# A change to a kernel

A Trainium2 kernel in raw Bass for eight cores. Each change is traced through the code before it is run; then its result is given, and at the end why.

## The inputs

From the reference program:

~~~python
D_MODEL = 1024
BATCH = 8
SEQ = 2048
DEPTH = 4
D_MIX = D_MODEL
EPS = 1e-6
GLA_HEADS = 4
GLA_DV_TOTAL = D_MIX // 2
GLA_DK_TOTAL = GLA_DV_TOTAL // 2
GLA_DK = GLA_DK_TOTAL // GLA_HEADS
GLA_DV = GLA_DV_TOTAL // GLA_HEADS
GLA_LOW_RANK = 16
GLA_GATE_NORM = 16.0
GLA_CHUNK = 64
S5_WIDTH = D_MIX // 4
S5_GROUP = 16
S5_GROUPS = S5_WIDTH // S5_GROUP
S5_STATE = 64
S5_DT_MIN = 1e-3
S5_DT_MAX = 1e-1
RG_WIDTH = D_MIX // 4
RG_HEADS = 4
RG_HEAD_DIM = RG_WIDTH // RG_HEADS
RG_CONV = 4
RG_C = 8.0
D_FF = 2816
FFN_CONV = 3
IN_SIZES = (GLA_DK_TOTAL, GLA_DK_TOTAL, GLA_DV_TOTAL, GLA_DV_TOTAL, GLA_LOW_RANK, S5_WIDTH, RG_WIDTH, RG_WIDTH)
D_IN = 2 * GLA_DK_TOTAL + 2 * GLA_DV_TOTAL + GLA_LOW_RANK + S5_WIDTH + 2 * RG_WIDTH
def setup_inputs(seed: int = 0) -> dict:
    key = jax.random.key(seed)
    ks = jax.random.split(key, 32)
    f32 = jnp.float32
    L = DEPTH
    G, P = S5_GROUPS, S5_STATE
    def nrm(k, shape, scale):
        return scale * jax.random.normal(k, shape, f32)
    def gain(k, shape):
        return 1.0 + 0.02 * jax.random.normal(k, shape, f32)
    a0 = jax.random.uniform(ks[23], (L, RG_WIDTH), f32, 0.9, 0.999)
    return {
        "x": jax.random.normal(ks[0], (BATCH, SEQ, D_MODEL), f32),
        "attn_norm": gain(ks[1], (L, D_MODEL)),
        "w_in": nrm(ks[2], (L, D_MODEL, D_IN), D_MODEL ** -0.5),
        "gla_w_gk_up": nrm(ks[3], (L, GLA_LOW_RANK, GLA_DK_TOTAL), GLA_LOW_RANK ** -0.5),
        "gla_b_gk": nrm(ks[4], (L, GLA_DK_TOTAL), 0.1),
        "gla_norm": gain(ks[5], (L, GLA_DV)),
        "s5_lambda_re": -0.5 + nrm(ks[6], (L, G, P), 0.01),
        "s5_lambda_im": jnp.pi * jnp.arange(P, dtype=f32) + nrm(ks[7], (L, G, P), 0.01),
        "s5_log_dt": jax.random.uniform(ks[8], (L, G), f32, math.log(S5_DT_MIN), math.log(S5_DT_MAX)),
        "s5_b_re": nrm(ks[9], (L, G, P, S5_GROUP), (2 * S5_GROUP) ** -0.5),
        "s5_b_im": nrm(ks[10], (L, G, P, S5_GROUP), (2 * S5_GROUP) ** -0.5),
        "s5_c_re": nrm(ks[11], (L, G, S5_GROUP, P), (2 * P) ** -0.5),
        "s5_c_im": nrm(ks[12], (L, G, S5_GROUP, P), (2 * P) ** -0.5),
        "s5_d": nrm(ks[13], (L, S5_WIDTH), 1.0),
        "s5_w_glu": nrm(ks[14], (L, S5_WIDTH, S5_WIDTH), S5_WIDTH ** -0.5),
        "s5_b_glu": nrm(ks[15], (L, S5_WIDTH), 0.01),
        "s5_norm": gain(ks[16], (L, S5_WIDTH)),
        "rg_conv_w": nrm(ks[17], (L, RG_CONV, RG_WIDTH), RG_CONV ** -0.5),
        "rg_conv_b": nrm(ks[18], (L, RG_WIDTH), 0.01),
        "rg_w_a": nrm(ks[19], (L, RG_HEADS, RG_HEAD_DIM, RG_HEAD_DIM), RG_HEAD_DIM ** -0.5),
        "rg_b_a": nrm(ks[20], (L, RG_WIDTH), 0.01),
        "rg_w_x": nrm(ks[21], (L, RG_HEADS, RG_HEAD_DIM, RG_HEAD_DIM), RG_HEAD_DIM ** -0.5),
        "rg_b_x": nrm(ks[22], (L, RG_WIDTH), 0.01),
        "rg_lambda": jnp.log(a0) - jnp.log1p(-a0),
        "rg_norm": gain(ks[24], (L, RG_WIDTH)),
        "w_out": nrm(ks[25], (L, D_MIX, D_MODEL), D_MIX ** -0.5),
        "mlp_norm": gain(ks[26], (L, D_MODEL)),
        "w_up": nrm(ks[27], (L, D_MODEL, 2 * D_FF), D_MODEL ** -0.5),
        "mlp_conv_w": nrm(ks[28], (L, FFN_CONV, D_FF), FFN_CONV ** -0.5),
        "mlp_conv_b": nrm(ks[29], (L, D_FF), 0.01),
        "w_down": nrm(ks[30], (L, D_FF, D_MODEL), D_FF ** -0.5),
        "final_norm": gain(ks[31], (D_MODEL,)),
    }
~~~

## The kernel

This version passes the check below. Parts that the changes do not touch are left out, as marked.

~~~python
import contextlib
import math
import numpy as np
import concourse.bass as bass
import concourse.mybir as mybir
from concourse.bass_utils import run_bass_kernel_spmd
F32 = mybir.dt.float32
BF16 = mybir.dt.bfloat16
I32 = mybir.dt.int32
ALU = mybir.AluOpType
AF = mybir.ActivationFunctionType
DEPTH = 4
NT = 2048
TB = 512
NBB = 4
# ... lines 16 to 28 left out
class Steps:
    def __init__(self, handle, names):
        self.h = handle
        self.place = {n: i for i, n in enumerate(names)}
        assert len(self.place) == len(names)
        self.per = len(names)
        self.n = 0
    def at(self, blk, name):
        return blk * self.per + self.place[name] + 1
    def end(self, blk):
        return (blk + 1) * self.per
    def did(self, ins, blk, name):
        assert self.n + 1 == self.at(blk, name), (self.n, blk, name)
        ins.then_inc(self.h, 1)
        self.n += 1
# ... lines 44 to 51 left out
        self.depth, self.wide = depth, wide
# ... lines 53 to 59 left out
def build_program(nlayers=DEPTH):
# ... lines 61 to 73 left out
    win_d = dram("w_in", [DEPTH, 14, 128, 8, 128])
# ... lines 75 to 79 left out
    low = lambda name, shape: nc.dram_tensor(name, shape, BF16).ap()
    win_b = low("win_b", [DEPTH, 14, 128, 8, 128])
# ... lines 82 to 92 left out
    def alloc(name, shape, dt, at=None):
# ... lines 94 to 100 left out
    def A_(name, shape, dt):
        return alloc(name, shape, dt)[0]
    xb = [A_("xb%d" % i, [128, 8, TB], F32) for i in range(3)]
    AM = A_("AM", [128, 8, TB], BF16)
    AF_ = A_("AF", [128, 8, TB], BF16)
    interm = A_("interm", [128, NJ, TB], BF16)
# ... lines 107 to 111 left out
    wct = [A_("wct%d" % i, [128, 8, 128], BF16) for i in range(4)]
    qkg0 = cur[0]
    qT = A_("qT", [128, 2, TB], BF16)
    kT = A_("kT", [128, 2, TB], BF16)
    gT = A_("gT", [128, 4, TB], BF16)
# ... lines 117 to 120 left out
    uT = A_("uT", [128, 2, TB], BF16)
    PT, _ = alloc("PT", [128, 2, TB], BF16, at=ut0)
    rx = A_("rx", [128, 2, 3 + TB], F32)
    rg0 = (cur[0] + 31) // 32 * 32
    rgT = A_("rgT", [128, 2, TB], BF16)
# ... lines 126 to 130 left out
    W2, _ = alloc("W2", [128, 8, 64], F32, at=w20)
    U = A_("U", [128, 2, 2, 128], F32)
    xc0 = cur[0]
    XC = A_("XC", [128, 2, TB], F32)
    T1 = A_("T1", [128, TB], F32)
# ... lines 136 to 142 stand in the diff
    Ts = A_("Ts", [128, 8, 64], F32)
    s50 = cur[0]
    Gr = A_("Gr", [128, 8, 64], F32)
    Gi = A_("Gi", [128, 8, 64], F32)
    W1 = A_("W1", [128, 8, 64], F32)
    s5_end = cur[0]
    y2b, _ = alloc("y2b", [128, 2, TB], BF16, at=w20)
    YT = [Gr[:].rearrange("p a c -> p (a c)"), Gi[:].rearrange("p a c -> p (a c)")]
    W1f = W1[:].rearrange("p a c -> p (a c)")
    Rn = A_("Rn", [128, TB], F32)
    E5 = A_("E5", [128, 8, 9, 2, 32], BF16)
# ... lines 154 to 159 stand in the diff
    rgc = [A_("rgc%d" % i, [128, 16], F32) for i in range(2)]
    cst = A_("cst", [128, NCC], F32)
    identb = A_("identb", [128, 128], BF16)
    onesb = A_("onesb", [128, 128], BF16)
    segb = A_("segb", [128, TB], BF16)
# ... lines 165 to 173 left out
    gm = small[:, 0:16].rearrange("p (q n) -> p q n", n=8)
    gd = small[:, 16:34].rearrange("p (q n) -> p q n", n=9)
# ... lines 176 to 181 left out
    S = {}
# ... lines 183 to 185 left out
        S[name], o = alloc("su_" + name, shape, dt, at=o)
        assert o <= s5_end
    for n in ['dt', 'ar', 'th', 'nr', 'den', 'kr', 'ki', 'w8a', 'w8b']:
# ... lines 189 to 197 left out
    t2f = Lb[:].rearrange("p k t -> p (k t)")
    t2w = XC[:, 1, :].rearrange("p (a c) -> p a c", c=64)
    t1w = XC[:, 0, :].rearrange("p (a c) -> p a c", c=64)
    ps = nc.alloc_psum_tensor("ps", [128, 8, 512], F32)
    cmask = cst[:, CC_MASK:CC_MASK + 128]
    st = contextlib.ExitStack()
# ... lines 204 to 213 stand in the diff
    ip_pe = Steps(sem("ip_pe"), INT)
# ... lines 215 to 223 stand in the diff
                                   'o0', 'o1', 'o2', 'o3', 'o4', 'o5', ('y', 0), ('y', 1), ('gl', 0), ('gl', 1), ('n', 0), ('n', 1)])
    s5_act = Steps(sem("s5_act"), [('gelu', 0), ('gelu', 1), ('th', 0), ('th', 1), ('sq', 0), ('sq', 1), 'ln', 'ex'])
    s5_pe = Steps(sem("s5_pe"), [*[('h', a) for a in range(4)], ('y', 0), ('y', 1), ('glu', 0), ('glu', 1), 'n'])
    s5_pool = Steps(sem("s5_pool"), ['p0', 'p1', 'p2', 'p3', 'cr', 'ci', 's0', ('c', 0), ('c', 1)])
# ... lines 228 to 234 stand in the diff
                  [('sc', 2 * p), ('sc', 2 * p + 1), ('kv', p), ('O', 2 * p), ('O', 2 * p + 1), ('ss', 2 * p), ('ss', 2 * p + 1)]]])
    op_pe = Steps(sem("op_pe"), list(K8))
    op_dve = Steps(sem("op_dve"), list(K8))
    ff_pe = Steps(sem("ff_pe"), [(s, j) for j in range(NJ) for s in 'ug'] + [('d', i) for i in K8])
    ff_act = Steps(sem("ff_act"), [x for j in range(NJ) for x in ([('gelu', j - 1)] if j else []) + [('i', j)]] + [('gelu', NJ - 1)])
    ff_dve = Steps(sem("ff_dve"), [x for j in range(NJ) for x in ([('tt', j - 1)] if j else []) + [('s1', j), ('cy', j), ('ed', j), ('s2', j)]] + [('tt', NJ - 1)])
    ff_pool = Steps(sem("ff_pool"), ['e0', 'e1', 'e2', 'e3'])
    fd_dve = Steps(sem("fd_dve"), list(K8))
    cst_dve = Steps(sem("cst_dve"), ['ones', 'eps0', 'eps1', 'eps2', 'hpi', 'ln8', 'lnh', 'kt', 'e5', 's0'])
    su_dve = Steps(sem("su_dve"), ['g0', 'g1', 'g2', 'g3', 'k1', 'k2', 'nb', 'ha', 'hx', 'hg', 'tA', 'clip9', 'w8', 'ang', 'clipT',
                                   'abs9', 'absT', 'B', 'E5r', 'E5', 'Wr', 'W'])
    su_chain = Steps(sem("su_chain"), [0])
    su_act = Steps(sem("su_act"), ['e', 'l', 'dt', 'eA', 'mag', 'sn9', 'snT', 'cs9', 'csT', *[('KT', a) for a in range(4)],
                                   *[('WH', n) for n in K8]])
    su_pe = Steps(sem("su_pe"), ['KT', *[('WH', n) for n in K8]])
    su_pool = Steps(sem("su_pool"), ['Wx0'])
    cst_l, idb_l, sgb_l, pz_l, lw_l, st_l = [Loads(sem(n)) for n in ("cst_l", "idb_l", "sgb_l", "pz_l", "lw_l", "st_l")]
    low_l = [[Loads(sem("low_l%d_%d" % (l, g))) for g in range(3)] for l in range(DEPTH)]
    pl_l = [Loads(sem("pl_l%d" % i)) for i in range(2)]
    x_l = [Loads(sem("x_l%d" % i)) for i in range(3)]
    ring = lambda name, depth, wide: Ring([sem("%s_%d" % (name, i)) for i in range(2 * depth)], depth, wide)
# ... lines 256 to 259 left out
    bk_wct, bk_up, bk_wv = [[Loads(sem("%s_%d" % (n, i))) for i in range(d)] for n, d in (("bk_wct", 4), ("bk_up", 3), ("bk_wv", 1))]
# ... lines 261 to 269 left out
    WCT = 23
    nwct = lambda m, i: WCT * m + i
    IN_W = {n: i for i, n in enumerate([n for n in INT if n[0] != 'v'])}
# ... lines 273 to 285 left out
    part = lambda q: slice(2 * q, 2 * q + 2)
    def load(e, sig, out, in_):
        e.dma_start(out=out, in_=in_).then_inc(sig.h, 16)
    def kept(bk, n):
# ... lines 290 to 302 stand in the diff
            pm, pi = (w - 4) // WCT, (w - 4) % WCT
            if pi < 15:
                e.wait_ge(ip_pe.h, ip_pe.at(pm, [n for n in INT if n[0] != 'v'][pi]))
            else:
# ... lines 307 to 315 left out
    def load_wv(e, m):
        if m >= 2:
            e.wait_ge(ff_pe.h, ff_pe.end(m - 2))
        elif m == 1:
            e.wait_ge(ip_pe.h, ip_pe.at(0, 'v3'))
# ... lines 321 to 338 left out
    def load_dn(e, s, i):
        if s == 0 and i < 2:
            e.wait_ge(*kept(bk_wv, 0))
        if i >= 2:
            e.wait_ge(ff_pe.h, ff_pe.at(s, ('d', i - 2)))
        elif s + 1 < NBLK:
            e.wait_ge(ip_pe.h, ip_pe.at(s + 1, 'v3'))
        else:
            e.wait_ge(ff_pe.h, ff_pe.end(s - 1))
        load(e, dn_l.sig(8 * s + i), wdn[i % 2][:], (wdn_b if s else wdn_d)[s // NBB][i])
# ... lines 349 to 369 left out
    def tensor_program(e):
        def mm(out, lhsT, rhs, start, stop, **kw):
            return e.matmul(out, lhsT=lhsT, rhs=rhs, start=start, stop=stop, **kw)
        def norm_sum(q, src):
            if q == 0:
                e.wait_ge(cst_dve.h, cst_dve.end(0))
            if q > 0:
                e.wait_ge(nm_act.h, nm_act.at(q - 1, 'ln'))
# ... lines 378 to 413 left out
        def rg_gates(m, k):
# ... lines 415 to 419 left out
            e.wait_ge(rg_act.h, rg_act.at(m, ('xcb', k)))
            for gi in range(2):
                for hl in range(2):
                    ins = mm(ps[QS(hl), 6 + gi, :], rgw[QS(hl), gi, k, :], xcb[QS(hl), :], True, True)
                rg_pe.did(ins, m, (('gr', 'gi')[gi], k))
        def s5_h(m):
            e.wait_ge(ip_act.h, ip_act.at(m, 'x0'))
            e.wait_ge(ip_dve.h, ip_dve.at(m, 'x1'))
# ... lines 428 to 437 left out
        def s5_y(m):
            e.wait_ge(s5_dve.h, s5_dve.at(m, 'o5'))
            e.wait_ge(rg_act.h, rg_act.at(m, ('ti', 0)))
            if m > 0:
                e.wait_ge(s5_pool.h, s5_pool.at(m - 1, 's0'))
            for k in range(2):
                for tau in range(8):
                    mm(ps[:, 6 + k, tau * 64:512], KT[:, k, tau, :], uT[:, k, 0:(8 - tau) * 64], tau == 0, False, skip_group_check=True)
                for t in K8:
                    for ri in range(2):
                        for a in range(4):
                            ins = mm(ps[32 * a:32 * a + 32, 6 + k, t * 64:(t + 1) * 64], E5[:, 4 * k + a, t + 1, ri, :],
                                     S5S[:, 2 * a + k, ri, 0:64], False, t == 7 and ri == 1 and a == 3,
# ... lines 451 to 471 stand in the diff
            s5_pe.did(ins, m, 'n')
            for kk in range(2):
                e.wait_ge(rg_act.h, rg_act.at(m, ('sq', kk)))
                ins = mm(ps[:, 5, :], onesb[:], AM[:, 6 + kk, :], kk == 0, kk == 1)
            rg_pe.did(ins, m, 'n')
# ... lines 477 to 487 stand in the diff
                    e.wait_ge(s5_act.h, s5_act.at(m, 'ln'))
                    e.wait_ge(rg_act.h, rg_act.at(m, 'nln'))
                else:
                    e.wait_ge(ga_dve.h, ga_dve.at(m, ('stt', hl)))
                for b in range(4):
                    tb = slice(b * 128, (b + 1) * 128)
                    ins = mm(ps[:, 4 + hl, tb], kT[QS(hl), p, tb], qT[QS(hl), p, tb], True, True)
                ga_pe.did(ins, m, ('sc', h))
        def ga_kv(m, p):
            if p == 0:
                e.wait_ge(ga_act.h, ga_act.at(m, 'kt0'))
                e.wait_ge(ga_dve.h, ga_dve.at(m, 'kt1'))
            else:
                e.wait_ge(ga_act.h, ga_act.at(m, ('ln', 1)))
# ... lines 502 to 507 left out
            ga_pe.did(ins, m, ('kv', p))
        def ga_out(m, p):
            for hl in range(2):
                h = 2 * p + hl
                e.wait_ge(ga_dve.h, ga_dve.at(m, ('m', h)))
# ... lines 513 to 515 left out
                for n in range(1 if m % NBB == 0 else 0, 8):
                    e.wait_ge(ga_act.h, ga_act.at(m, ('V', p, n)))
                    ins = mm(ps[:, 4 + hl, n * 64:(n + 1) * 64], Vb[QS(hl), n, :], qT[QS(hl), p, n * 64:(n + 1) * 64],
                             False, n == 7, skip_group_check=True)
                ga_pe.did(ins, m, ('O', h))
        def ga_ss(m, p):
            e.wait_ge(ga_dve.h, ga_dve.at(m, ('U', p, 7)))
            for hl in range(2):
                h = 2 * p + hl
                e.wait_ge(ga_act.h, ga_act.at(m, ('sq', h)))
                ins = mm(ps[:, 6 + hl, :], onesb[:], AM[:, h, :], True, True)
                ga_pe.did(ins, m, ('ss', h))
        def out_tile(m, i):
            w = nwct(m, 15 + i)
            e.wait_ge(*wct_l.landed(w))
            if i == 0:
                e.wait_ge(ga_dve.h, ga_dve.end(m))
                e.wait_ge(rg_dve.h, rg_dve.end(m))
# ... lines 534 to 536 left out
            for k in K8:
                ins = mm(ps[:, 4 + i % 4, :], wct[w % 4][:, k, :], AM[:, k, :], k == 0, k == 7)
            op_pe.did(ins, m, i)
        def mix_step(m, j):
            if j == 2:
                s5_h(m)
            for c in IN_AT.get(j, ()):
                in_tile(m, c)
            if j == 3:
                rg_gates(m, 0)
            elif j == 6:
                s5_y(m)
# ... lines 549 to 557 stand in the diff
                ga_tr(m)
                ga_scores(m, 0)
            elif j == 15:
                ga_kv(m, 0)
            elif j == 16:
# ... lines 563 to 672 left out
    def scalar_program(e):
# ... lines 674 to 678 left out
        def norm_rstd(q):
# ... lines 680 to 683 left out
            e.wait_ge(nm_act.h, nm_act.at(q, 'ln'))
# ... lines 685 to 708 left out
        def evict(m, n, out):
            e.wait_ge(ip_pe.h, ip_pe.at(m, n))
            c = INT.index(n)
            return act(out, ps[:, 4 + c % 2, :], AF.Copy)
        def ev(m, n):
            c = INT.index(n)
            bank = ps[:, 4 + c % 2, :]
            e.wait_ge(ip_pe.h, ip_pe.at(m, n))
            if n == 'u0':
                if m > 0:
                    e.wait_ge(s5_dve.h, s5_dve.end(m - 1))
                ins = e.copy(out=by_s(0), in_=rows_by_s(bank))
            elif n == 'x0':
                e.wait_ge(rg_pool.h, rg_pool.at(m, 'hist'))
                ins = e.copy(out=rx[:, 0, 3:3 + TB], in_=bank)
            elif n[0] == 'r':
                ins = act(rgT[:, int(n[1]), :], bank, AF.Gelu_apprx_tanh)
            elif n == 'q0':
                ins = e.copy(out=qT[:, 0, :], in_=bank)
            elif n == 'k0':
                ins = e.copy(out=kT[:, 0, :], in_=bank)
            elif n[0] == 'v':
                ins = e.copy(out=vtok[:, int(n[1]), :], in_=bank)
            elif n[0] == 'g' and n != 'gl':
                if int(n[1]) >= 2:
# ... lines 734 to 740 stand in the diff
            e.wait_ge(rg_dve.h, rg_dve.at(m, ('c3', k)))
            if k == 1:
                e.wait_ge(rg_pe.h, rg_pe.at(m, ('gi', 0)))
            rg_act.did(e.copy(out=xcb[:], in_=XC[:, k, :]), m, ('xcb', k))
        def rg_tanh(m, k):
            l = m // NBB
            if k == 1:
                e.wait_ge(rg_dve.h, rg_dve.at(m, ('mul', 0)))
                e.wait_ge(rg_pool.h, rg_pool.at(m, ('hl', 0)))
            e.wait_ge(rg_pe.h, rg_pe.at(m, ('gr', k)))
            rg_act.did(act(T1[:], ps[:, 6, :], AF.Tanh, scale=0.5, bias=Rc(l, R_HA + k)), m, ('tr', k))
            e.wait_ge(rg_pe.h, rg_pe.at(m, ('gi', k)))
            rg_act.did(act(T2[:], ps[:, 7, :], AF.Tanh, scale=0.5, bias=Rc(l, R_HX + k)), m, ('ti', k))
        def rg_decay(m, k):
            l = m // NBB
            e.wait_ge(rg_act.h, rg_act.at(m, ('tr', k)))
            rg_act.did(act(Aa[:], T1[:], AF.Exp, scale=Rc(l, R_K1 + k), bias=Rc(l, R_K1 + k)), m, ('ea', k))
            e.wait_ge(rg_act.h, rg_act.at(m, ('ea', k)))
            rg_act.did(act(T1[:], T1[:], AF.Exp, scale=Rc(l, R_K2 + k), bias=Rc(l, R_K2 + k)), m, ('e2', k))
        def rg_root(m, k):
            e.wait_ge(rg_dve.h, rg_dve.at(m, ('min', k)))
            rg_act.did(act(T1[:], T1[:], AF.Ln, scale=-1.0, bias=1.0), m, ('ln', k))
            e.wait_ge(rg_act.h, rg_act.at(m, ('ln', k)))
            rg_act.did(act(T1[:], T1[:], AF.Exp, scale=0.5, bias=lnh), m, ('ex', k))
        def s5_gelu(m):
            for k in range(2):
                e.wait_ge(s5_dve.h, s5_dve.at(m, ('y', k)))
                s5_act.did(act(YT[k], YT[k], AF.Gelu_apprx_tanh), m, ('gelu', k))
        def s5_tanh(m):
            l = m // NBB
            for kk in range(2):
                e.wait_ge(s5_pe.h, s5_pe.at(m, ('glu', kk)))
                if kk == 1:
                    e.wait_ge(s5_dve.h, s5_dve.at(m, ('gl', 0)))
                s5_act.did(act(W1f, ps[:, 6 + kk, :], AF.Tanh, scale=0.5, bias=Rc(l, R_HG + kk)), m, ('th', kk))
        def mix_sq(m):
            e.wait_ge(ip_pe.h, ip_pe.end(m))
            for kk in range(2):
                e.wait_ge(s5_dve.h, s5_dve.at(m, ('gl', kk)))
                s5_act.did(act(AM[:, 4 + kk, :], YT[kk], AF.Square, scale=0.5), m, ('sq', kk))
            for kk in range(2):
                e.wait_ge(rg_dve.h, rg_dve.at(m, ('mul', kk)))
                rg_act.did(act(AM[:, 6 + kk, :], XC[:, kk, :], AF.Square), m, ('sq', kk))
        def ga_gate(m):
# ... lines 785 to 791 stand in the diff
                ga_act.did(act(Lb[:, p, :], Lb[:, p, :], AF.Ln, bias=1.0), m, 'l%d' % p)
        def mix_rstd(m):
            e.wait_ge(s5_pe.h, s5_pe.at(m, 'n'))
            s5_act.did(act(W1f, ps[:, 4, :], AF.Ln, bias=epsb[256]), m, 'ln')
            e.wait_ge(rg_pe.h, rg_pe.at(m, 'n'))
            e.wait_ge(rg_pool.h, rg_pool.at(m, ('hl', 1)))
            rg_act.did(act(T1[:], ps[:, 5, :], AF.Ln, bias=epsb[256]), m, 'nln')
            e.wait_ge(s5_act.h, s5_act.at(m, 'ln'))
            s5_act.did(act(W1f, W1f, AF.Exp, scale=-0.5), m, 'ex')
            e.wait_ge(rg_act.h, rg_act.at(m, 'nln'))
            rg_act.did(act(T1[:], T1[:], AF.Exp, scale=-0.5), m, 'nex')
        def ga_r(m):
            e.wait_ge(ga_dve.h, ga_dve.at(m, 're'))
            ga_act.did(act(gr_, gr_, AF.Exp, scale=-1.0 / 16), m, 'r')
        def ga_eqk(m):
            for p in range(2):
                e.wait_ge(ga_dve.h, ga_dve.at(m, 'D%d' % p))
                ga_act.did(act(ERS[p][:], Lb[:, p, :], AF.Exp, scale=-1.0 / 16, bias=ln8), m, 'eq%d' % p)
            for p in range(2):
                e.wait_ge(ga_act.h, ga_act.at(m, 'eq%d' % p))
                ga_act.did(act(Lb[:, p, :], Lb[:, p, :], AF.Exp, scale=1.0 / 16), m, 'ek%d' % p)
        def ga_kt(m):
            e.wait_ge(ga_pe.h, ga_pe.at(m, 'tr0'))
            ga_act.did(e.copy(out=ktok[:, :, 0, :], in_=ps[:, 6, :].rearrange("p (b c) -> p b c", c=128)), m, 'kt0')
        def ga_v(m, p):
            for n in K8:
                if n == 0:
                    if p == 1:
                        e.wait_ge(ga_pe.h, ga_pe.at(m, ('O', 1)))
                    if m > 0:
                        e.wait_ge(ga_dve.h, ga_dve.at(m - 1, ('U', p, 7)))
                else:
                    e.wait_ge(ga_dve.h, ga_dve.at(m, ('U', p, n - 1)))
# ... lines 825 to 829 left out
                ga_act.did(ins, m, ('V', p, n))
        def ga_sq(m, p):
            for h in (2 * p, 2 * p + 1):
                e.wait_ge(ga_pe.h, ga_pe.at(m, ('O', h)))
                ga_act.did(act(AM[:, h, :], ps[:, 4 + h % 2, :], AF.Square), m, ('sq', h))
        def ga_rstd(m, p):
            for h in (2 * p, 2 * p + 1):
                e.wait_ge(ga_pe.h, ga_pe.at(m, ('ss', h)))
                if p == 1:
                    e.wait_ge(ga_dve.h, ga_dve.at(m, ('mul', h - 2)))
                ga_act.did(act(ERS[h % 2][:], ps[:, 6 + h % 2, :], AF.Ln, bias=epsb[128]), m, ('ln', h))
            for h in (2 * p, 2 * p + 1):
                e.wait_ge(ga_act.h, ga_act.at(m, ('ln', h)))
                ga_act.did(act(ERS[h % 2][:], ERS[h % 2][:], AF.Exp, scale=-0.5), m, ('ex', h))
        def mix_step(m, j):
            if j == 0:
# ... lines 846 to 850 left out
                ev(m, 'u0')
            elif j == 1:
                ev(m, 'x0')
            elif j == 2:
                rg_xcb(m, 0)
            elif j == 3:
                ev(m, 'r0')
# ... lines 858 to 894 stand in the diff
                ga_v(m, 0)
            elif j == 16:
                ga_sq(m, 0)
            elif j == 17:
# ... lines 899 to 918 left out
        def setup_step(l, n):
            P = l % 2
            if n == 0:
# ... lines 922 to 928 left out
                if l > 0:
                    e.wait_ge(s5_dve.h, s5_dve.end(NBB * l - 1))
                    e.wait_ge(rg_dve.h, rg_dve.end(NBB * l - 1))
# ... lines 932 to 1015 left out
    def vector_program(e):
        def tt_(out, in0, in1, op):
            return e.tensor_tensor(out=out, in0=in0, in1=in1, op=op)
# ... lines 1019 to 1036 left out
        def norm(q, src, dst, l, gcol):
            e.wait_ge(nm_act.h, nm_act.at(q, 'ex'))
            for k in K8:
                nm_dve.did(stt_(dst[:, k, :], src[:, k, :], Gc(l, gcol + k), Rn[:], ALU.mult, ALU.mult), q, k)
        def ev(m, n):
            c = INT.index(n)
            bank = ps[:, 4 + c % 2, :]
            e.wait_ge(ip_pe.h, ip_pe.at(m, n))
            if n == 'u1':
                ins = e.tensor_copy(out=by_s(1), in_=rows_by_s(bank))
            elif n == 'x1':
                e.wait_ge(rg_pool.h, rg_pool.at(m, 'hist'))
                ins = e.tensor_copy(out=rx[:, 1, 3:3 + TB], in_=bank)
            elif n == 'q1':
                ins = e.tensor_copy(out=qT[:, 1, :], in_=bank)
            elif n == 'k1':
                ins = e.tensor_copy(out=kT[:, 1, :], in_=bank)
            elif n[0] == 'v':
                ins = e.tensor_copy(out=vtok[:, int(n[1]), :], in_=bank)
            else:
                e.wait_ge(ip_act.h, ip_act.at(m, n))
                ins = stt_(gT[:, int(n[1]), :], Lb[:, c % 2, :], 1.0, bank, ALU.add, ALU.mult)
            ip_dve.did(ins, m, n)
        def conv(m, k):
            l = m // NBB
            w = lambda tap: PLc(l, PL_RCW + k * 4 + tap)
            if k == 0:
                e.wait_ge(ip_act.h, ip_act.at(m, 'x0'))
            else:
                e.wait_ge(ip_dve.h, ip_dve.at(m, 'x1'))
            rg_dve.did(ts_(XC[:, k, :], rx[:, k, 3:3 + TB], w(3), PLc(l, PL_RCB + k), ALU.mult, ALU.add), m, ('c0', k))
            for tap in range(3):
                e.wait_ge(rg_dve.h, rg_dve.at(m, ('c%d' % tap, k)))
                rg_dve.did(stt_(XC[:, k, :], rx[:, k, tap:tap + TB], w(tap), XC[:, k, :], ALU.mult, ALU.add), m, ('c%d' % (tap + 1), k))
        def rg_in(m, k):
            e.wait_ge(rg_act.h, rg_act.at(m, ('e2', k)))
            rg_dve.did(ts_(T1[:], T1[:], 0.999999, None, ALU.min), m, ('min', k))
            e.wait_ge(rg_act.h, rg_act.at(m, ('ti', k)))
            e.wait_ge(rg_dve.h, rg_dve.at(m, ('c3', k)))
            rg_dve.did(stt_(T2[:], T2[:], 1.0, XC[:, k, :], ALU.add, ALU.mult), m, ('m1', k))
        def rg_scan(m, k):
            e.wait_ge(rg_act.h, rg_act.at(m, ('ex', k)))
            e.wait_ge(rg_dve.h, rg_dve.at(m, ('m1', k)))
            rg_dve.did(tt_(T2[:], T2[:], T1[:], ALU.mult), m, ('m2', k))
            e.wait_ge(rg_dve.h, rg_dve.at(m, ('m2', k)))
            if m % NBB > 0:
                e.wait_ge(rg_pool.h, rg_pool.at(m - 1, ('hl', k)))
            rg_dve.did(scan_(T1[:], Aa[:], T2[:], hlast[:, k:k + 1] if m % NBB > 0 else 0.0), m, ('scan', k))
            e.wait_ge(rg_dve.h, rg_dve.at(m, ('scan', k)))
            e.wait_ge(ip_act.h, ip_act.at(m, 'r%d' % k))
            e.wait_ge(rg_act.h, rg_act.at(m, ('xcb', k)))
            rg_dve.did(tt_(XC[:, k, :], T1[:], rgT[:, k, :], ALU.mult), m, ('mul', k))
        def rg_n(m):
            l = m // NBB
            e.wait_ge(rg_act.h, rg_act.at(m, 'nex'))
            for k in range(2):
                rg_dve.did(stt_(AM[:, 6 + k, :], XC[:, k, :], Gc(l, G_RG + k), T1[:], ALU.mult, ALU.mult), m, ('n', k))
# ... lines 1094 to 1117 left out
        def s5_unrot(m):
# ... lines 1119 to 1130 left out
            s5_dve.did(tt_(S5S[:, :, 1, 1:65], W1[:], W2[:], ALU.add), m, 'o5')
# ... lines 1132 to 1139 left out
        def s5_gl(m):
            for kk in range(2):
                e.wait_ge(s5_act.h, s5_act.at(m, ('th', kk)))
                e.wait_ge(s5_pool.h, s5_pool.at(m, ('c', kk)))
                s5_dve.did(stt_(YT[kk], W1f, 1.0, YT[kk], ALU.add, ALU.mult), m, ('gl', kk))
        def s5_n(m):
            l = m // NBB
            e.wait_ge(s5_act.h, s5_act.at(m, 'ex'))
            for kk in range(2):
                s5_dve.did(stt_(AM[:, 4 + kk, :], YT[kk], Gc(l, G_S5 + kk), W1f, ALU.mult, ALU.mult), m, ('n', kk))
        def ga_scan(m):
            e.wait_ge(sgb_l.h, sgb_l.after(1))
            for p in range(2):
                e.wait_ge(ga_act.h, ga_act.at(m, 'l%d' % p))
                ga_dve.did(scan_(Lb[:, p, :], segb[:], Lb[:, p, :], 0.0), m, 'sc%d' % p)
        def ga_mid(m):
            Lc = Lb[:].rearrange("p q (n c) -> p q n c", c=64)
            e.wait_ge(ga_dve.h, ga_dve.at(m, 'sc1'))
            ga_dve.did(e.tensor_copy(out=gm, in_=Lc[:, :, :, 31]), m, 'gm')
            if m % NBB > 0:
                ins = e.tensor_copy(out=gd[:, :, 0:1], in_=gd[:, :, 8:9])
            else:
                ins = e.memset(gd[:, :, 0:1], 0.0)
            ga_dve.did(ins, m, 'cy')
            e.wait_ge(ga_dve.h, ga_dve.at(m, 'cy'))
            ga_dve.did(tt_(gd[:, :, 1:9], Lc[:, :, :, 63], gm, ALU.subtract), m, 'gd')
            e.wait_ge(ga_dve.h, ga_dve.at(m, 'gd'))
            ga_dve.did(tt_(gr_, gd[:, :, 0:8], gm, ALU.add), m, 're')
            for p in range(2):
# ... lines 1169 to 1179 stand in the diff
        def ga_mask(m, p):
            for hl in range(2):
                h = 2 * p + hl
                e.wait_ge(ga_pe.h, ga_pe.at(m, ('sc', h)))
                if p == 1:
                    e.wait_ge(ga_pe.h, ga_pe.at(m, ('O', hl)))
                ga_dve.did(tt_(PT[:, hl, :].rearrange("p (b c) -> p b c", c=128), ps[:, 4 + hl, :].rearrange("p (b c) -> p b c", c=128),
                               cmask.unsqueeze(1).broadcast_to([128, 4, 128]), ALU.mult), m, ('m', h))
        def ga_u(m, p):
            e.wait_ge(ga_pe.h, ga_pe.at(m, ('kv', p)))
            for n in K8:
                if n >= 1:
                    e.wait_ge(ga_act.h, ga_act.at(m, ('V', p, n - 1)))
                    e.wait_ge(ga_dve.h, ga_dve.at(m, ('U', p, n - 1)))
                kv = ps[:, 6 + n % 2, (n // 2) * 128:(n // 2 + 1) * 128]
                if n == 0 and m % NBB == 0:
                    if m > 0:
                        e.wait_ge(ga_act.h, ga_act.end(m - 1))
                    ins = e.tensor_copy(out=U[:, p, 0, :], in_=kv)
                else:
                    if n == 0:
                        e.wait_ge(ga_act.h, ga_act.at(m, 'r'))
                    ins = stt_(U[:, p, n % 2, :], U[:, p, (n + 1) % 2, :], gr_[:, p, n:n + 1], kv, ALU.mult, ALU.add)
                ga_dve.did(ins, m, ('U', p, n))
        def ga_fin(m, p):
            l = m // NBB
            for h in (2 * p, 2 * p + 1):
                e.wait_ge(ga_act.h, ga_act.at(m, ('ex', h)))
                ga_dve.did(stt_(ERS[h % 2][:], ps[:, 4 + h % 2, :], Gc(l, G_GN), ERS[h % 2][:], ALU.mult, ALU.mult), m, ('stt', h))
            for h in (2 * p, 2 * p + 1):
                e.wait_ge(ga_dve.h, ga_dve.at(m, ('stt', h)))
                ga_dve.did(tt_(AM[:, h, :], ERS[h % 2][:], gT[:, h, :], ALU.mult), m, ('mul', h))
        def out_add(m, i):
            e.wait_ge(op_pe.h, op_pe.at(m, i))
            X = xb[m % 3]
            op_dve.did(tt_(X[:, i, :], X[:, i, :], ps[:, 4 + i % 4, :], ALU.add), m, i)
        def mix_step(m, j):
            if j == 0:
# ... lines 1218 to 1221 left out
                ev(m, 'u1')
            elif j == 1:
                ev(m, 'x1')
            elif j == 2:
                conv(m, 0)
                s5_rot(m)
            elif j == 3:
# ... lines 1229 to 1263 stand in the diff
            elif j == 15:
                ga_u(m, 0)
            elif j == 17:
                ga_fin(m, 0)
            elif j == 18:
                ga_mask(m, 1)
                ga_u(m, 1)
            elif j == 20:
                ga_fin(m, 1)
# ... lines 1273 to 1275 left out
        def taps(s, j):
# ... lines 1277 to 1282 left out
            ff_dve.did(stt_(c[:, 1:TB], u[:, 0:TB - 1], w(1), c[:, 1:TB], ALU.mult, ALU.add), s, ('s1', j))
            e.wait_ge(ff_pool.h, ff_pool.at(s, 'e3'))
            ff_dve.did(e.tensor_copy(out=carry[:, j, :], in_=u[:, TB - 2:TB]), s, ('cy', j))
            e.wait_ge(ff_dve.h, ff_dve.at(s, ('s1', j)))
            ff_dve.did(tt_(c[:, 0:2], c[:, 0:2], edge[:, j, 0:2], ALU.add), s, ('ed', j))
            ff_dve.did(stt_(c[:, 2:TB], u[:, 0:TB - 2], w(0), c[:, 2:TB], ALU.mult, ALU.add), s, ('s2', j))
        def tt_up(s, j):
            e.wait_ge(ff_act.h, ff_act.at(s, ('gelu', j)))
            e.wait_ge(ff_pe.h, ff_pe.at(s, ('g', j)))
            ff_dve.did(tt_(interm[:, j, :], cv[j % 2][:], ps[:, 2 + j % 2, :], ALU.mult), s, ('tt', j))
        def down_add(s, i):
            e.wait_ge(ff_pe.h, ff_pe.at(s, ('d', i)))
            X = xb[s % 3]
            fd_dve.did(tt_(X[:, i, :], X[:, i, :], ps[:, i % 4, :], ALU.add), s, i)
# ... lines 1297 to 1471 left out
    def pool_program(e):
        def layer_loads(l):
            if l > 0:
                e.wait_ge(ga_pe.h, ga_pe.at(NBB * l - 1, 'gk1'))
# ... lines 1476 to 1481 left out
        def zero_wx(l):
            if l > 0:
                e.wait_ge(ga_dve.h, ga_dve.end(NBB * l - 1))
# ... lines 1485 to 1488 left out
        def edges(s):
# ... lines 1490 to 1492 left out
            if s % NBB == 0:
                for n in range(4):
                    if n == 3:
                        e.wait_ge(ff_pool.h, ff_pool.at(s, 'e2'))
# ... lines 1497 to 1502 left out
            ff_pool.did(e.tensor_tensor(out=edge[:, :, 2], in0=carry[:, :, 1], in1=w[:, :, 1], op=ALU.mult), s, 'e2')
            e.wait_ge(ff_pool.h, ff_pool.at(s, 'e2'))
# ... lines 1505 to 1507 left out
        def mix_step(m, j):
            if j == 0:
                if m % NBB == 0:
                    if m > 0:
                        e.wait_ge(rg_dve.h, rg_dve.end(m - 1))
                    ins = e.memset(rx[:, :, 0:3], 0.0)
                else:
                    e.wait_ge(rg_dve.h, rg_dve.end(m - 1))
                    ins = e.tensor_copy(out=rx[:, :, 0:3], in_=rx[:, :, TB:TB + 3])
                rg_pool.did(ins, m, 'hist')
            elif j == 5:
                e.wait_ge(s5_dve.h, s5_dve.at(m, ('i', 7)))
                gr, gi, tc, ts = [t[:, :, 63] for t in (Gr, Gi, Tc, Ts)]
# ... lines 1521 to 1527 left out
            elif j == 7:
# ... lines 1529 to 1534 left out
                for k in range(2):
                    e.wait_ge(s5_act.h, s5_act.at(m, ('gelu', k)))
                    s5_pool.did(e.tensor_copy(out=y2b[:, k, :], in_=YT[k]), m, ('c', k))
            elif j == 6:
                e.wait_ge(rg_dve.h, rg_dve.at(m, ('scan', 0)))
                rg_pool.did(e.tensor_copy(out=hlast[:, 0:1], in_=T1[:, TB - 1:TB]), m, ('hl', 0))
            elif j == 10:
                e.wait_ge(rg_dve.h, rg_dve.at(m, ('scan', 1)))
                rg_pool.did(e.tensor_copy(out=hlast[:, 1:2], in_=T1[:, TB - 1:TB]), m, ('hl', 1))
# ... lines 1544 to 1550 left out
        for s in range(-1, NBLK):
            m = s + 1 if s + 1 < NBLK else None
            for j in range(NJ):
# ... lines 1554 to 1558 left out
                if s == 0 and j + 2 < NJ and j > 0:
                    load_up(e, 0, j + 2)
                if m is not None:
                    mix_step(m, j)
                if m == 0:
# ... lines 1564 to 1571 stand in the diff
                load_up(e, 0, 0)
                load_up(e, 0, 1)
                for t in range(19, WCT):
                    load_wct(e, 0, t)
            for i in K8:
                if s == 0 and i < 6:
                    load_dn(e, 0, i + 2)
# ... lines 1579 to 1584 left out
    def sync_program(e):
# ... lines 1586 to 1588 left out
        tk = lambda s: slice((s % NBB) * TB, (s % NBB + 1) * TB)
# ... lines 1590 to 1595 left out
        def load_pz(l):
            if l > 0:
                e.wait_ge(rg_dve.h, rg_dve.at(NBB * l - 1, ('mul', 1)))
# ... lines 1599 to 1616 left out
        for s in range(-1, NBLK):
# ... lines 1618 to 1620 left out
            for j in range(NJ):
# ... lines 1622 to 1629 left out
                if m is not None:
                    for n in [INT[c] for c in IN_AT.get(j - 1, ())]:
                        if n[0] != 'v' and m > 0:
                            load_wct(e, m, IN_W[n] + 4)
                    for n in [INT[c] for c in IN_AT.get(j, ())]:
                        if n[0] != 'v' and m == 0:
# ... lines 1636 to 1645 stand in the diff
                    store_out((4, 9, 18).index(j))
                if s == NBLK - 1 and j == 10:
                    reload()
            for i in K8:
                if m == 0 and i in (0, 1):
# ... lines 1651 to 1665 left out
                if s > 0 and i < 6:
                    load_dn(e, s, i + 2)
# ... lines 1668 to 1739 left out
~~~

## The check

Each version is built for the chip and then run in the instruction-level simulator with its race detector on. The run must end, and the outputs must be finite and agree with the reference within bounds. A version can fail by a data race, a semaphore race, a deadlock, NaN or inf, wrong values, a read of memory that it has not written, or a refusal by the build. The simulator fills memory that was never written with NaN and refuses most reads of bytes that still belong to an earlier tile. The race detector takes semaphore waits and drains, with what follows from them, as order. Queue order serves between TensorE's matmuls and transposes, except in the row-tile case below; on another engine it does not order a compute instruction's write after an earlier compute instruction's read, whatever the distance. It also counts as data races, when nothing orders them, two engines on one PSUM bank and 32-partition quadrant, reads included; two matmuls from different row tiles of one tiling mode into one bank and quadrant; and two Pool instructions in which different Q7 cores both read or both write the same 16 partitions, the cores being counted from each operand's start partition. A wait on an engine's compute instruction covers its earlier compute instructions. Most reads of SBUF or PSUM bytes last written under another tensor's name are refused, padding included.

## Change 1, to the kernel above

~~~diff
--- before.py
+++ after.py
@@ -136,7 +136,6 @@
     T2 = A_("T2", [128, TB], F32)
     Aa = A_("Aa", [128, TB], F32)
     xcb = A_("xcb", [128, TB], BF16)
-    gkl = xcb
     l0 = cur[0]
     Lb = A_("Lb", [128, 2, TB], F32)
     Tc = A_("Tc", [128, 8, 64], F32)
@@ -154,6 +153,7 @@
     WH = A_("WH", [128, 2, 8, 2, 128], BF16)
     KT = A_("KT", [128, 2, 8, 128], BF16)
     S5S = A_("S5S", [128, 8, 2, 65], BF16)
+    gkl = A_("gkl", [128, TB], BF16)
     cv = [A_("cv%d" % i, [128, TB], F32) for i in range(2)]
     pl = [A_("pl%d" % i, [128, NPL], F32) for i in range(2)]
     gains = [A_("gains%d" % i, [128, 32], F32) for i in range(2)]
@@ -204,10 +204,10 @@
     def sem(name):
         return st.enter_context(nc.semaphore(name))
     K8 = range(8)
-    INT = ['u0', 'u1', 'x0', 'x1', 'r0', 'r1', 'q0', 'q1', 'k0', 'k1', 'v0', 'v1', 'v2', 'v3', 'g0', 'g1', 'g2', 'g3', 'gl']
-    IN_AT = {0: (0, 1), 1: (2, 3), 3: (4, 5), 4: (6, 7), 5: (8, 9), 6: (10, 11), 7: (12, 13), 8: (14, 15), 9: (16, 17), 10: (18,)}
-    IN_ACT = ['u0', 'x0', 'r0', 'r1', 'q0', 'k0', 'v0', 'v2', 'g0', 'g1', 'g2', 'g3', 'gl']
-    IN_DVE = ['u1', 'x1', 'q1', 'k1', 'v1', 'v3', 'g0', 'g1', 'g2', 'g3']
+    INT = ['u0', 'u1', 'x0', 'x1', 'r0', 'r1', 'gl', 'q0', 'q1', 'k0', 'k1', 'g0', 'g1', 'g2', 'g3', 'v0', 'v1', 'v2', 'v3']
+    IN_AT = {0: (0, 1), 1: (2, 3), 3: (4, 5), 4: (6, 7, 8), 5: (9, 10), 7: (11, 12), 8: (13, 14), 9: (15,), 10: (16,), 11: (17, 18)}
+    IN_ACT = ['u0', 'x0', 'r0', 'r1', 'gl', 'q0', 'k0', 'g0', 'g1', 'g2', 'g3', 'v0', 'v2']
+    IN_DVE = ['u1', 'x1', 'q1', 'k1', 'g0', 'g1', 'g2', 'g3', 'v1', 'v3']
     nm_act = Steps(sem("nm_act"), [*K8, 'ln', 'ex'])
     nm_pe = Steps(sem("nm_pe"), ['s'])
     nm_dve = Steps(sem("nm_dve"), list(K8))
@@ -215,9 +215,9 @@
     ip_act = Steps(sem("ip_act"), IN_ACT)
     ip_dve = Steps(sem("ip_dve"), IN_DVE)
     rg_pool = Steps(sem("rg_pool"), ['hist', ('hl', 0), ('hl', 1)])
-    rg_act = Steps(sem("rg_act"), [(s, k) for k in range(2) for s in ('xcb', 'tr', 'ti', 'ea', 'e2', 'ln', 'ex')]
+    rg_act = Steps(sem("rg_act"), [('xcb', 0), ('tr', 0), ('ti', 0), ('ea', 0), ('e2', 0), ('ln', 0), ('ex', 0), ('xcb', 1), ('tr', 1), ('ti', 1), ('ea', 1), ('e2', 1), ('ln', 1), ('ex', 1)]
                    + [('sq', 0), ('sq', 1), 'nln', 'nex'])
-    rg_dve = Steps(sem("rg_dve"), [('c%d' % i, 0) for i in range(4)] + [('min', 0), ('m1', 0)] + [('c%d' % i, 1) for i in range(4)]
+    rg_dve = Steps(sem("rg_dve"), [('c%d' % i, k) for k in range(2) for i in range(4)] + [('min', 0), ('m1', 0)]
                    + [('m2', 0), ('scan', 0), ('mul', 0), ('min', 1), ('m1', 1), ('m2', 1), ('scan', 1), ('mul', 1), ('n', 0), ('n', 1)])
     rg_pe = Steps(sem("rg_pe"), [('gr', 0), ('gi', 0), ('gr', 1), ('gi', 1), 'n'])
     s5_dve = Steps(sem("s5_dve"), ['a0', 'a1', 'a2', 'a3', 'a4', 'a5', *[(s, pr) for pr in K8 for s in 'ri'],
@@ -228,7 +228,7 @@
     ga_act = Steps(sem("ga_act"), ['e0', 'e1', 'l0', 'l1', 'r', 'eq0', 'eq1', 'ek0', 'ek1', 'kt0',
                                    *[x for p in range(2) for x in [('V', p, n) for n in K8] + [('sq', 2 * p), ('sq', 2 * p + 1),
                                      ('ln', 2 * p), ('ln', 2 * p + 1), ('ex', 2 * p), ('ex', 2 * p + 1)]]])
-    ga_dve = Steps(sem("ga_dve"), ['sc0', 'sc1', 'gm', 'cy', 'gd', 're', 'D0', 'D1', 'q0', 'q1', 'k0', 'k1', 'kt1',
+    ga_dve = Steps(sem("ga_dve"), ['sc0', 'sc1', 'gm', 'cy', 'gd', 're', 'D0', 'D1', 'k0', 'k1', 'q0', 'q1', 'kt1',
                                    *[x for p in range(2) for x in [('m', 2 * p), ('m', 2 * p + 1)] + [('U', p, n) for n in K8]
                                      + [('stt', 2 * p), ('stt', 2 * p + 1), ('mul', 2 * p), ('mul', 2 * p + 1)]]])
     ga_pe = Steps(sem("ga_pe"), ['gk0', 'gk1', 'tr0', 'tr1', *[x for p in range(2) for x in
@@ -290,13 +290,13 @@
         return bk[n % len(bk)].h, bk[n % len(bk)].after(n // len(bk) + 1)
     def wct_at(m, i, wide):
         l = m // NBB
-        if i < 14:
-            return (win_d if wide else win_b)[l][i]
-        if i == 14:
+        if i == 6:
             return (wgl_d if wide else wgl_b)[l]
+        if i < 15:
+            return (win_d if wide else win_b)[l][i if i < 6 else i - 1]
         return (wout_d if wide else wout_b)[l][i - 15]
     def wct_tile(w):
-        return wct[w % 4][:, :, 0:16] if w % WCT == 14 else wct[w % 4][:]
+        return wct[w % 4][:, :, 0:16] if w % WCT == 6 else wct[w % 4][:]
     def load_wct(e, m, i):
         w = nwct(m, i)
         if w >= 4:
@@ -451,21 +451,23 @@
                                      tile_position=(0, 32 * a), skip_group_check=True)
                 s5_pe.did(ins, m, ('y', k))
         def s5_glu(m):
-            e.wait_ge(rg_act.h, rg_act.at(m, ('ti', 1)))
             for k in range(2):
                 e.wait_ge(s5_pool.h, s5_pool.at(m, ('c', k)))
             for kk in range(2):
+                e.wait_ge(ga_act.h, ga_act.at(m, 'e%d' % kk))
                 for k in range(2):
                     ins = mm(ps[:, 6 + kk, :], wglu[:, k, kk * 128:(kk + 1) * 128], y2b[:, k, :], k == 0, k == 1)
                 s5_pe.did(ins, m, ('glu', kk))
         def ga_gk(m):
             for p in range(2):
-                e.wait_ge(s5_act.h, s5_act.at(m, ('th', p)))
+                e.wait_ge(rg_act.h, rg_act.at(m, (('tr', 'ti')[p], 1)))
                 if p == 0:
                     e.wait_ge(ip_act.h, ip_act.at(m, 'gl'))
                 ins = mm(ps[:, 6 + p, :], wgk[0:16, p * 128:(p + 1) * 128], gkl[0:16, :], True, True)
                 ga_pe.did(ins, m, 'gk%d' % p)
         def mix_norm_sums(m):
+            e.wait_ge(ip_act.h, ip_act.at(m, 'v2'))
+            e.wait_ge(ip_dve.h, ip_dve.at(m, 'v3'))
             for kk in range(2):
                 e.wait_ge(s5_act.h, s5_act.at(m, ('sq', kk)))
                 ins = mm(ps[:, 4, :], onesb[:], AM[:, 4 + kk, :], kk == 0, kk == 1)
@@ -477,11 +479,12 @@
         def ga_tr(m):
             for p in range(2):
                 e.wait_ge(ga_dve.h, ga_dve.at(m, 'k%d' % p))
-                e.wait_ge(ga_act.h, ga_act.at(m, 'l%d' % p))
+                e.wait_ge(s5_act.h, s5_act.at(m, ('th', p)))
                 for b in range(4):
                     ins = mm(ps[:, 6 + p, b * 128:(b + 1) * 128], kT[:, p, b * 128:(b + 1) * 128], identb[:], True, True)
                 ga_pe.did(ins, m, 'tr%d' % p)
         def ga_scores(m, p):
+            e.wait_ge(ga_dve.h, ga_dve.at(m, 'q%d' % p))
             for hl in range(2):
                 h = 2 * p + hl
                 if p == 0:
@@ -549,9 +552,9 @@
             elif j == 8:
                 rg_gates(m, 1)
             elif j == 9:
+                ga_gk(m)
+            elif j == 10:
                 s5_glu(m)
-            elif j == 11:
-                ga_gk(m)
             elif j == 12:
                 mix_norm_sums(m)
             elif j == 14:
@@ -734,7 +737,8 @@
                     e.wait_ge(ip_dve.h, ip_dve.at(m, 'g%d' % (int(n[1]) - 2)))
                 ins = act(Lb[:, c % 2, :], bank, AF.Tanh, scale=0.5)
             else:
-                e.wait_ge(rg_pe.h, rg_pe.at(m, ('gi', 1)))
+                if m > 0:
+                    e.wait_ge(ga_pe.h, ga_pe.at(m - 1, 'gk1'))
                 ins = e.copy(out=gkl[0:16, :], in_=ps[0:16, 4 + c % 2, :])
             ip_act.did(ins, m, n)
         def rg_xcb(m, k):
@@ -785,7 +789,7 @@
             l = m // NBB
             for p in range(2):
                 e.wait_ge(ga_pe.h, ga_pe.at(m, 'gk%d' % p))
-                e.wait_ge(ip_dve.h, ip_dve.at(m, 'g%d' % (2 + p)))
+                e.wait_ge(ip_dve.h, ip_dve.at(m, 'g3'))
                 ga_act.did(act(Lb[:, p, :], ps[:, 6 + p, :], AF.Exp, scale=-1.0, bias=Rc(l, R_NB + p)), m, 'e%d' % p)
             for p in range(2):
                 e.wait_ge(ga_act.h, ga_act.at(m, 'e%d' % p))
@@ -858,37 +862,36 @@
                 ev(m, 'r1')
                 rg_tanh(m, 0)
             elif j == 4:
+                ev(m, 'gl')
                 ev(m, 'q0')
+            elif j == 5:
                 rg_decay(m, 0)
-            elif j == 5:
                 ev(m, 'k0')
                 rg_root(m, 0)
             elif j == 6:
-                ev(m, 'v0')
                 rg_xcb(m, 1)
             elif j == 7:
-                ev(m, 'v2')
+                ev(m, 'g0')
+                ev(m, 'g1')
                 s5_gelu(m)
             elif j == 8:
-                ev(m, 'g0')
-                ev(m, 'g1')
+                ev(m, 'g2')
+                ev(m, 'g3')
                 rg_tanh(m, 1)
             elif j == 9:
-                ev(m, 'g2')
-                ev(m, 'g3')
+                ev(m, 'v0')
+                rg_decay(m, 1)
+                ga_gate(m)
+                rg_root(m, 1)
+            elif j == 10:
                 s5_tanh(m)
-            elif j == 10:
-                ev(m, 'gl')
-                rg_decay(m, 1)
-                rg_root(m, 1)
             elif j == 11:
+                ev(m, 'v2')
                 mix_sq(m)
-                ga_gate(m)
             elif j == 12:
+                ga_r(m)
+                ga_eqk(m)
                 mix_rstd(m)
-                ga_r(m)
-            elif j == 13:
-                ga_eqk(m)
             elif j == 14:
                 ga_kt(m)
             elif j == 15:
@@ -1169,11 +1172,11 @@
                 ga_dve.did(tt_(Lc[:, p], Lc[:, p], gm[:, p, :].unsqueeze(2).broadcast_to([128, 8, 64]), ALU.subtract), m, 'D%d' % p)
         def ga_qk(m):
             for p in range(2):
+                e.wait_ge(ga_act.h, ga_act.at(m, 'ek%d' % p))
+                ga_dve.did(tt_(kT[:, p, :], kT[:, p, :], Lb[:, p, :], ALU.mult), m, 'k%d' % p)
+            for p in range(2):
                 e.wait_ge(ga_act.h, ga_act.at(m, 'eq%d' % p))
                 ga_dve.did(tt_(qT[:, p, :], qT[:, p, :], ERS[p][:], ALU.mult), m, 'q%d' % p)
-            for p in range(2):
-                e.wait_ge(ga_act.h, ga_act.at(m, 'ek%d' % p))
-                ga_dve.did(tt_(kT[:, p, :], kT[:, p, :], Lb[:, p, :], ALU.mult), m, 'k%d' % p)
         def ga_kt(m):
             e.wait_ge(ga_pe.h, ga_pe.at(m, 'tr1'))
             ga_dve.did(e.tensor_copy(out=ktok[:, :, 1, :], in_=ps[:, 7, :].rearrange("p (b c) -> p b c", c=128)), m, 'kt1')
@@ -1229,35 +1232,34 @@
                 s5_scan(m)
             elif j == 4:
                 ev(m, 'q1')
-                rg_in(m, 0)
                 conv(m, 1)
             elif j == 5:
                 s5_unrot(m)
+                rg_in(m, 0)
                 ev(m, 'k1')
             elif j == 6:
                 rg_scan(m, 0)
-                ev(m, 'v1')
             elif j == 7:
                 s5_y(m)
-                ev(m, 'v3')
-            elif j == 8:
                 ev(m, 'g0')
                 ev(m, 'g1')
-            elif j == 9:
+            elif j == 8:
                 ev(m, 'g2')
                 ev(m, 'g3')
+            elif j == 9:
+                rg_in(m, 1)
+            elif j == 10:
+                ev(m, 'v1')
+                ga_scan(m)
+                rg_scan(m, 1)
                 s5_gl(m)
-            elif j == 10:
-                rg_in(m, 1)
-                rg_scan(m, 1)
             elif j == 11:
-                ga_scan(m)
-            elif j == 12:
                 ga_mid(m)
+                ev(m, 'v3')
             elif j == 13:
+                ga_qk(m)
                 s5_n(m)
                 rg_n(m)
-                ga_qk(m)
             elif j == 14:
                 ga_kt(m)
                 ga_mask(m, 0)
@@ -1564,8 +1566,8 @@
                     for n in [INT[c] for c in IN_AT.get(j - 1, ())]:
                         if n[0] != 'v':
                             load_wct(e, 0, IN_W[n] + 4)
-                if s == 0 and j in (10, 15):
-                    load_dn(e, 0, j // 5 - 2)
+                if s == 0 and j in (12, 16):
+                    load_dn(e, 0, j // 4 - 3)
                 if s > 0:
                     copy_step(s, j)
             if s == -1:
@@ -1636,10 +1638,10 @@
                             keep_wct(e, IN_W[n])
                         elif n == 'v0' and m == 0:
                             keep_wv(e)
-                if j in (10, 15) and s > 0:
-                    if j == 10 and (s == 1 or s % NBB == 0):
+                if j in (12, 16) and s > 0:
+                    if j == 12 and (s == 1 or s % NBB == 0):
                         e.wait_ge(low_l[s // NBB][2].h, low_l[s // NBB][2].after(LOW_GROUPS[2]))
-                    load_dn(e, s, j // 5 - 2)
+                    load_dn(e, s, j // 4 - 3)
                 if s >= 0 and s % NBB == 2 and j == 15 and s // NBB + 1 < nlayers:
                     load_pz(s // NBB + 1)
                 if s == NBLK - 1 and j in (4, 9, 18):
~~~

### Trace

1. The hunks in order.
- `gkl` stops being a name for `xcb` and becomes its own `[128, TB]` BF16 tile, 1 KiB per partition.
- `INT`, `IN_AT`, `IN_ACT` and `IN_DVE` are reordered: `gl` moves to index 6 and the v tiles to 15..18. Bank parity `4 + c % 2` follows.
- The `rg_act`, `rg_dve` and `ga_dve` lists are rewritten.
- `wct_at` and `wct_tile` move the 16-column tile from 14 to 6.
- On TensorE, `s5_glu` and `ga_gk` swap, and waits change in them, in `mix_norm_sums`, `ga_tr` and `ga_scores` (banks 4 to 7).
- On ScalarE, `gl` eviction, `ga_gate` and the step table change.
- On VectorE, `ga_qk` and the step table change.
- `load_dn` moves from j 10/15 to 12/16.

2. Do the counters match issue order, which `did` asserts?
- `ip_act`: u0 (j0), x0 (j1), r0 r1 (j3), gl q0 (4), k0 (5), g0 g1 (7), g2 g3 (8), v0 (9), v2 (11). This equals `IN_ACT`.
- `ip_dve`: u1, x1, q1 (4), k1 (5), g0 g1 (7), g2 g3 (8), v1 (10), v3 (11). Equal.
- `rg_dve`: conv 0 (j2), conv 1 (j4), min0 m1 (j5), m2 scan mul (j6), min1 m1 (j9), the rest (j10). Equal.
- `rg_act`: xcb0, tr ti (3), ea e2 ln ex (5), xcb1 (6), tr ti (8), ea e2 ln ex (9). Equal.
- `ga_act`: e0 e1 l0 l1 (j9), then r, eq0 eq1, ek0 ek1 (j12). `ga_dve`: k0 k1 q0 q1, then kt1. Equal.

3. Do the weights follow their names? `IN_W` gives gl 6, q0 7 and g3 14. `wct_at` returns `wgl` for 6 and `win[i - 1]` above it: q0 gives 6 and g3 gives 13, as in the old order. `wct_tile` tests 6. The bodies of `in_tile` and `keep_wct` are left out.

4. Is a slot load issued in time, with three tiles at j = 4? Tile q1 is w = 8, loaded for `r0` (4 + 4). At j = 4 that iterates `IN_AT.get(3)`, waits on `ip_pe` r0, and the tile goes to slot 0. For m = 0 the load is on the Pool queue, which has no mix step at 4.
Tile k1 (w = 10) is issued at j = 5 for `gl`. Pool first passes its wait on `('i', 7)`, a j = 3 scan result, which needs no k1. Loads 11 and 12 need q0 and q1 read. Last trip: g3 (14) issues 18, then `range(19, WCT)` continues. No cycle appears.

5. Banks 4 and 5. gl is c = 6, bank 4; q0 bank 5; g0 bank 5; v0 bank 5; v1 bank 4; v2 bank 5; v3 bank 4. The final evictions are v2 for bank 5 and v3 for bank 4. `mix_norm_sums` waits on exactly `'v2'` on `ip_act` and `'v3'` on `ip_dve` before writing 4 and 5. The reuse waits inside `in_tile` are left out.

6. Banks 6 and 7, which must be guarded between engines per bank and quadrant, as the Trainium skill's PSUM page states.
- `rg_gates(1)` fills 6 and 7; `tr1` reads 6 and `ti1` reads 7. `ga_gk` waits on `(('tr', 'ti')[p], 1)`.
- `e0` and `e1` read them; `s5_glu` waits on `'e%d' % kk`.
- `th` reads them; `ga_tr` waits on `('th', p)`.
Every hand-over has its wait; the removed `ti1` wait is implied by `e0`, later on ScalarE.

7. Lb. g0 and g2 now use `Lb[:, 1]`, g1 and g3 use `Lb[:, 0]`. The old per-p wait would have named the wrong half. It became `ip_dve.at(m, 'g3')`, which covers every gate read before `e0` writes.

8. gkl. Rows 0:16 are written by `e.copy(out=gkl[0:16, :]` and only `gkl[0:16, :]` is read, after `ip_act` gl. The rewrite for the next block waits on `gk1` of m - 1. Nothing unwritten is read. The SBUF total cannot be formed from the printed lines, and growth is 1 KiB.

9. Possible deadlock at j = 9 to 12.
- j 9: `ga_gk` waits on `ti1` (ScalarE j 8). ScalarE issues v0, ea, e2, e0..l1, then `rg_root` waits on `min1`, which VectorE issues after e2.
- j 10: VectorE takes v1, then `ga_scan` after l1, `rg_scan(1)` after ex1, then `s5_gl` after `th0`. `th0` needs glu, which needs only e0 and the Pool casts of j 7. `th1` needs `gl0`, which needs `th0`.
- j 11: v2 needs v0 evicted, v3 needs v1. `mix_sq` waits on `ip_pe.end`, then on gl and mul, the latter two from j 10 or earlier.
- j 12: `ga_r` and `ga_eqk` wait on `re` and `D`, issued before `ev(m, 'v3')`. `mix_rstd` needs `n` from TensorE, which needs v3 and both squares.
No edge leads back.

10. Does the moved `ga_eqk` overwrite something? Its D waits follow `rg_scan(1)` and `s5_gl` on VectorE, hence `th1` and glu too. The placement of `ERS` is left out. Lb is rewritten in place by ek after eq: it waits on `eq%d`. In `mix_rstd`, W1f's last reader gl1 and T1's reader mul1 were waited on in `mix_sq`, and T1's Pool reader by `('hl', 1)`.

11. `ga_qk` now multiplies kT first. `ga_tr` waits on `k%d`, and the later q products would no longer be covered by that. `ga_scores` gained `ga_dve.at(m, 'q%d' % p)`, before qT is read. `ga_out` follows the scores. `out_tile` waits on `rg_dve.end`, which comes after `s5_n` on VectorE, and on `ga_dve.end`.

12. Down weights. `load_dn` waits on v3 of s + 1, now at j 11, and is issued at 12 and 16; `12 // 4 - 3` is 0 and `16 // 4 - 3` is 1. At s = 0 it also waits on the kept copy of wv. Down matmuls come after the j loop, so nothing at j < 12 needs it.

13. Waits elsewhere that leaned on old positions. `load_pz` waits on mul1, which now precedes `s5_gl`. At j = 15 the sync queue has already waited, in `load_dn` at 12, on v3, which follows `s5_glu` on TensorE.
`layer_loads` waits only on `'gk1'` of the old layer, and gk1 now precedes `s5_glu`, the reader of `wglu`. Does it write `wglu`? The loads, any further wait and the call site are left out. If it does, with nothing else waited, that would be a race. The printed lines neither show it nor close it.

14. Weighing. Banks, counters, slot order and the new tile close on printed waits, and no cycle was found. The riskiest new access is `ga_gk` writing banks 6 and 7 ahead of the glu product; `(('tr', 'ti')[p], 1)` and `'e%d' % kk` close it. The unresolved place is the `gk1` wait in `layer_loads`, which would give a data race. The forecast is a pass, with that reservation.

Verdict before the run: it passes the check (chance of passing: 60 in 100).

### Result

The version passed the check. It also gave the right result on a Trainium2 chip.

## Why change 1 passed

A near version failed with a data race:

~~~text
RaceCondition: Single-core race (core 0)
READ(qT_59) without proper synchronization with prior op WRITE(qT_59) which is DVE instruction #167, but this READ is only synchronized with DVE instructions through #166.
Prior Instruction I-28659 : DVE TensorTensor out=[dt.bfloat16@qT_59_set:[[1024, 128], [1, 512]]] in=[dt.bfloat16@qT_59_set:[[1024, 128], [1, 512]], dt.float32@Aa_76_set:[[512, 128], [1, 512]]] op=AluOpType.mult  update:S[ga_dve]++1
[cut]
~~~

From that version to this one:

~~~diff
--- before.py
+++ after.py
@@ -137,5 +137,4 @@
     Aa = A_("Aa", [128, TB], F32)
     xcb = A_("xcb", [128, TB], BF16)
-    gkl = xcb
     l0 = cur[0]
     Lb = A_("Lb", [128, 2, TB], F32)
@@ -486,4 +485,5 @@
                 ga_pe.did(ins, m, 'tr%d' % p)
         def ga_scores(m, p):
+            e.wait_ge(ga_dve.h, ga_dve.at(m, 'q%d' % p))
             for hl in range(2):
                 h = 2 * p + hl
@@ -1259,4 +1259,6 @@
             elif j == 13:
                 ga_qk(m)
+                s5_n(m)
+                rg_n(m)
             elif j == 14:
                 ga_kt(m)
@@ -1264,7 +1266,4 @@
             elif j == 15:
                 ga_u(m, 0)
-            elif j == 16:
-                s5_n(m)
-                rg_n(m)
             elif j == 17:
                 ga_fin(m, 0)
~~~

The change makes `ga_qk` issue the kT products before the qT products, and `ga_dve` lists `'k0', 'k1', 'q0', 'q1'`. `ga_tr` waits on `'k%d'`, which in the old order came after both q products; now that wait covers neither of them. TensorE reads qT in `ga_scores`, and the added `e.wait_ge(ga_dve.h, ga_dve.at(m, 'q%d' % p))` orders that read after the VectorE write.

The near version lacks this line. Its message names a READ of `qT_59` synchronized with DVE instructions "through #166", while the write is #167, a `TensorTensor` multiply by `Aa_76` that increments `ga_dve`. That is a q product one instruction past the awaited one. Likely it is `q0`, directly after `k1`, with the reader in `ga_scores`; the message prints no reader.

The rule is the check's: the detector takes semaphore waits as order, and a wait on an engine's compute instruction covers its earlier compute instructions, not later ones. The near version also placed `s5_n` and `rg_n` at j 16 instead of 13, and kept the line `gkl = xcb`, which the later allocation of `gkl` overrides; neither concerns qT.

In the kernel before the change, the order q then k let the `k0` and `k1` waits of `ga_tr`, issued before `ga_scores` on TensorE, protect qT.

The trace in hindsight. The forecast was right. Step 11 decided it: it names the lost cover and the `'q%d' % p` wait that restores it, though step 14 ranked the bank 6 and 7 hand-over as riskier. One detail is false: step 2 puts the rest of `rg_dve` at j 10, but `('n', 0)` and `('n', 1)` are issued by `rg_n` at j 13; the order still equals the list, so its conclusion holds. Step 13 left the `gk1` wait in `layer_loads` open because the loads are left out; the pass shows no race there, and its lines remain unseen. Steps 3, 5 and 10 rest partly on left-out bodies: `in_tile`, `keep_wct` and the placement of `ERS`. The message's `Aa_76` operand shows a q factor under the name Aa, whose last reader on VectorE before the gate factors, the second `rg_scan`, is issued before the D steps that `ga_eqk` waits on.

To carry over. When the order of two products on one engine is swapped, check each consumer that waited only on the formerly later one: its count no longer covers the other, and that buffer's reader needs a wait that does, its own or an earlier one on its engine, or, if it is on the producing engine, an explicit drain between.
